# A change to a kernel

A Trainium2 kernel in Tile. Each change is traced through the code before it is run; then its result is given, and at the end why.

## The inputs

From the reference program:

~~~python
D_MODEL = 1024
BATCH = 1
SEQ = 256
DEPTH = 2
GRID_W = 64
CTX_LEN = 256
ROPE_BASE = 10000.0
N_MOD = 6
MLA_HEADS = 8
MLA_Q_RANK = 256
MLA_KV_RANK = 128
MLA_NOPE = 64
MLA_ROPE = 32
MLA_V = 64
MLA_SCALE = (MLA_NOPE + MLA_ROPE) ** -0.5
Q_BLOCK = 128
RET_HEADS = 8
RET_DK = 64
RET_DV = 64
RET_CHUNK = 128
DN_HEADS = 8
DN_DK = 128
DN_DV = 128
DN_CONV = 5
DN_CHUNK = 64
PEER_HEADS = 8
PEER_KEYS = 128
PEER_N = PEER_KEYS * PEER_KEYS
PEER_QDIM = 256
PEER_TOPK = 16
PEER_BLOCK = 128
DEEPNORM_ALPHA = (2 * DEPTH) ** 0.25
DEEPNORM_BETA = (8 * DEPTH) ** -0.25
N_EVEN = (DEPTH + 1) // 2
N_ODD = DEPTH // 2
AR_SIZES = (MLA_Q_RANK, MLA_KV_RANK, MLA_ROPE, RET_HEADS * RET_DK, RET_HEADS * RET_DK, RET_HEADS * RET_DV, RET_HEADS * RET_DV)
AR_IN = MLA_Q_RANK + MLA_KV_RANK + MLA_ROPE + 2 * RET_HEADS * RET_DK + 2 * RET_HEADS * RET_DV
AR_OUT = MLA_HEADS * MLA_V + RET_HEADS * RET_DV
DN_IN = 2 * DN_HEADS * DN_DK + 2 * DN_HEADS * DN_DV + 4 * DN_HEADS
~~~

The reference program's inputs, by name, type and shape:

~~~text
x: float32 [1, 256, 1024]
c: float32 [1, 1024]
ctx: float32 [1, 256, 1024]
c_ctx: float32 [1024]
ada_w: float32 [2, 1024, 6144]
ada_b: float32 [2, 6144]
ln1_g: float32 [2, 1024]
ln1_b: float32 [2, 1024]
ln2_g: float32 [2, 1024]
ln2_b: float32 [2, 1024]
ar_w_in: float32 [1, 1024, 2464]
mla_q_norm: float32 [1, 256]
mla_w_uq: float32 [1, 256, 768]
mla_kv_norm: float32 [1, 128]
mla_w_ukv: float32 [1, 128, 1024]
ret_gn_g: float32 [1, 512]
ar_w_out: float32 [1, 1024, 1024]
dn_w_in: float32 [1, 1024, 4128]
dn_conv: float32 [1, 5, 3072]
dn_a_log: float32 [1, 2, 8]
dn_dt_bias: float32 [1, 2, 8]
dn_norm_g: float32 [1, 128]
dn_w_out: float32 [1, 1024, 1024]
peer_w_q: float32 [2, 1024, 2048]
peer_k1: float32 [2, 8, 128, 128]
peer_k2: float32 [2, 8, 128, 128]
peer_u: float32 [2, 16384, 1024]
peer_v: float32 [2, 16384, 1024]
~~~

## The kernel

This version passes the check below. Parts that the changes do not touch are left out, as marked.

~~~python
# ... lines 1 to 6 stand in the diff
from concourse import mybir
F32 = mybir.dt.float32
F32R = mybir.dt.float32r
F16 = mybir.dt.float16
I32 = mybir.dt.int32
U32 = mybir.dt.uint32
AF = mybir.ActivationFunctionType
ALU = mybir.AluOpType
AX = mybir.AxisListType
PSUM = bass.MemoryType.PSUM
DRAM = bass.MemoryType.DRAM
P = 128
D = 1024
KD = D // P
T = 256
NTB = T // P
T2 = 2 * T
ALPHA = math.sqrt(2.0)
MLA_SCALE = 96.0 ** -0.5
NH = 8
NE = 128
TOPK = 16
OH = 16
WG = 32
# ... lines 31 to 36 stand in the diff
def _consts():
    c = {}
    c["ident"] = np.eye(P, dtype=np.float32)
    def rope(dim):
        n = dim // 4
        inv = 10000.0 ** (-np.arange(n, dtype=np.float64) / n)
        row = np.repeat(np.arange(T // 64), 64).astype(np.float64)
        col = np.tile(np.arange(64), T // 64).astype(np.float64)
        ang = np.concatenate([row[:, None] * inv, col[:, None] * inv], axis=-1)
        return np.cos(ang).T, np.sin(ang).T
    cos, sin = rope(32)
    cosf = np.concatenate([cos, cos])
    sinf = np.concatenate([-sin, sin])
    qt = np.zeros((P, 2 * T))
    qt[:64] = 1.0
    qt[64:96, :T] = 1.0
    qt[64:96, T:] = cosf
    qt[96:, T:] = sinf
    c["ropeq"] = qt.astype(np.float32)
    kt = np.zeros((P, 2 * T))
    kt[64:, :T] = 1.0
    kt[0:32, T:] = kt[32:64, T:] = sinf
    kt[64:96, T:] = kt[96:, T:] = cosf
    c["ropek"] = kt.astype(np.float32)
    cos, sin = rope(64)
    c["rcos"] = np.tile(np.concatenate([cos, cos]), (2, 1)).astype(np.float32)
    c["rsin"] = np.tile(np.concatenate([-sin, sin]), (2, 1)).astype(np.float32)
    perm = np.zeros((P, P), np.float32)
    for m in range(P):
        perm[(m // 64) * 64 + (m % 64 + 32) % 64, m] = 1.0
    c["perm"] = perm
    lg = np.log1p(-np.exp2(-5.0 - np.arange(NH)))[:, None, None]
    t = np.arange(T, dtype=np.float64)
    dself = np.exp(np.abs(t[None, :] - t[:, None])[None] * lg) * 0.125
    dctx = (np.exp((T + t[None, :] - t[:, None])[None] * lg) + np.exp((T - t[None, :] + t[:, None])[None] * lg)) * 0.125
    def lay(d):
        return np.ascontiguousarray(d.reshape(NH, NTB, P, T).transpose(0, 2, 1, 3)).astype(np.float32)
    c["dself"], c["dctx"] = lay(dself), lay(dctx)
    blk = np.zeros((P, P), np.float32)
    blk[:64, :64] = blk[64:, 64:] = 1.0 / 64
    c["blk"] = blk
    half = np.zeros((P, 2), np.float32)
    half[:64, 0] = half[64:, 1] = 1.0
    c["half"] = half
    i = np.arange(P)
    c["gt"] = (i[:, None] > i[None, :]).astype(np.float32)
    c["le"] = (i[:, None] <= i[None, :]).astype(np.float32)
    c["lt"] = (i[:, None] < i[None, :]).astype(np.float32)
    c["ge"] = (i[:, None] >= i[None, :]).astype(np.float32)
    q = i // 32
    c["own"] = (q[:, None] == np.arange(4)[None, :]).astype(np.float32)
    c["par"] = (q[:, None] % 2 == np.arange(2)[None, :]).astype(np.float32)
    c["nxt"] = np.stack([(q[:, None] + s == np.arange(4)[None, :]) & (q[:, None] % 2 == (1 - s) // 2) for s in (1, -1)], 1).astype(np.float32)
    return c
SMALL = {"ident": [P], "gt": [P], "le": [P], "lt": [P], "ge": [P], "own": [4], "par": [2], "nxt": [2, 4], "half": [2],
         "ada_c": [2, 6, KD], "ln_c": [2, 2, 2, KD], "q_norm": [2], "kv_norm": [1], "gn_g": [4],
         "dn_conv": [24, 5], "dn_al": [16], "dn_dt": [16], "dn_ng": [1]}
def _kmaj(w):
    k, n = w.shape
    return np.ascontiguousarray(w.reshape(k // P, P, n).transpose(1, 0, 2))
def _chunks(w):
    k, n = w.shape
    return np.ascontiguousarray(w.reshape(k // P, P, n // P, P).transpose(2, 1, 0, 3))
def _bcast(v):
    return np.ascontiguousarray(np.broadcast_to(v[None, :], (P, v.shape[0])))
def _cols(v):
    return np.ascontiguousarray(v.reshape(-1, P).T)
def layout(i):
    i = {k: np.asarray(v) for k, v in i.items()}
    a = {}
    x = np.concatenate([i["ctx"][0], i["x"][0]])
    a["x"] = np.ascontiguousarray(x.reshape(4, P, D).transpose(1, 0, 2))
    a["xT"] = _kmaj(np.ascontiguousarray(x.T))
    a["cc"] = np.ascontiguousarray(np.stack([_cols(i["c_ctx"]), _cols(i["c"][0])], -1))
    a["c_row"] = np.ascontiguousarray(np.broadcast_to(np.stack([i["c_ctx"], i["c"][0]]), (P, 2, D)))
    a["ada_w"] = np.ascontiguousarray(i["ada_w"][0, :, :2 * D].reshape(KD, P, 4, 512).transpose(2, 1, 0, 3))
    a["ada_t"] = np.ascontiguousarray(i["ada_w"].transpose(0, 2, 1).reshape(2, 6, KD, P, D))
    a["ada_c"] = np.ascontiguousarray(i["ada_b"].reshape(2, 6, KD, P).transpose(3, 0, 1, 2))
    for n in ("ln1_g", "ln1_b", "ln2_g", "ln2_b"):
        a[n] = np.stack([_bcast(i[n][l]) for l in range(2)])
    a["ln_c"] = np.ascontiguousarray(np.stack([np.stack([np.stack([_cols(i[f"ln{w}_{z}"][l]) for z in "gb"], 1) for w in (1, 2)], 1) for l in range(2)], 1))
    w = i["ar_w_in"][0]
    kr = w[:, 384:416]
    sw = np.concatenate([kr[:, 16:], kr[:, :16]], 1)
    wt = np.concatenate([w[:, :384], sw, sw, kr, kr, w[:, 416:1440], w[:, 1952:2464]], 1)
    a["ar_in"] = _chunks(wt)
    a["ar_rv"] = _kmaj(w[:, 1440:1952])
    uq = i["mla_w_uq"][0].reshape(256, NH, 96)
    r = uq[:, :, 64:]
    uq = np.concatenate([uq, r[:, :, 16:], r[:, :, :16]], -1)
    a["uq"] = _kmaj(uq.reshape(256, NH * P))
    ukv = i["mla_w_ukv"][0]
    a["uk"] = np.ascontiguousarray(ukv)
    a["uv"] = np.ascontiguousarray(ukv.reshape(P, NH, P)[:, :, 64:].reshape(P, 512))
    a["q_norm"] = _cols(i["mla_q_norm"][0])
    a["kv_norm"] = _cols(i["mla_kv_norm"][0])
    a["gn_g"] = _cols(i["ret_gn_g"][0])
    a["ar_out"] = _kmaj(i["ar_w_out"][0])
    w = i["dn_w_in"][0]
    a["dn_in"] = _chunks(w[:, :4096])
    a["dn_ab"] = _kmaj(w[:, 4096:])
    a["dn_conv"] = np.ascontiguousarray(i["dn_conv"][0].reshape(5, 24, P).transpose(2, 1, 0))
    a["dn_al"] = _bcast(i["dn_a_log"][0].reshape(16))
    a["dn_dt"] = _bcast(i["dn_dt_bias"][0].reshape(16))
    a["dn_ng"] = _cols(i["dn_norm_g"][0])
    a["dn_out"] = _kmaj(i["dn_w_out"][0])
    a["p_wq"] = np.stack([_chunks(i["peer_w_q"][l]) for l in range(2)])
    k12 = np.stack([i["peer_k1"], i["peer_k2"]], 2)
    a["p_k"] = np.ascontiguousarray(k12.transpose(0, 4, 1, 2, 3).reshape(2, P, 16, P))
    a["p_u"] = np.ascontiguousarray(i["peer_u"].reshape(2, NE, P, KD, P).transpose(0, 1, 4, 3, 2))
    a["p_v"] = np.ascontiguousarray(i["peer_v"].reshape(2, NE, P, D))
    a.update(_consts())
    a["small"] = np.concatenate([a.pop(n).reshape(P, -1) for n in SMALL], 1)
    return a
def weave(*gens, until=None, steps=1):
    live = list(gens)
    while live:
        for g in list(live):
            if next(g, live) is live:
# ... lines 156 to 170 stand in the diff
    def tile(self, shape, dtype, tag=None, **kw):
        pool, tag, bufs = self.other.get(tag, (self.pool, tag, kw.pop("bufs", None)))
        return pool.tile(shape, dtype, tag=tag, **{**kw, "bufs": bufs})
class Model:
    def __init__(self, nc, tc, a, dbg=None):
        self.nc, self.tc, self.a = nc, tc, a
        self.dbg = dbg or (lambda *x: None)
        self.n = 0
    def pool(self, es, name, bufs=1, space=None, side="left"):
        kw = {} if space is None else {"space": space}
        return es.enter_context(self.tc.tile_pool(name=name, bufs=bufs, side=side, reuse_waits="tile", **kw))
    def mm(self, out, l, r, start=True, stop=True):
        self.nc.tensor.matmul(out, l, r, start=start, stop=stop)
    def mm3(self, out, ls, rs, start, stop):
        m = self.mm
        m(out, ls[0], rs[0], start, False)
        m(out, ls[0], rs[1], False, False)
        m(out, ls[1], rs[0], False, stop)
    def split(self, pool, x, shape, tag, bufs=None, eng=None, hi_eng="act"):
        nc = self.nc
        self.n += 1
        hi = pool.tile(shape, F32R, tag=tag + "h", name=f"{tag}h{self.n}", bufs=bufs)
        lo = pool.tile(shape, F32R, tag=tag + "l", name=f"{tag}l{self.n}", bufs=bufs)
        if hi_eng == "act":
            nc.scalar.activation(hi, x, AF.Copy)
        else:
            nc.vector.tensor_copy(hi, x)
        (eng or nc.vector).tensor_sub(lo, x, hi.bitcast(F32))
        return hi, lo
    def consts(self, es):
        nc = self.nc
        p = self.const = self.pool(es, "const")
        small = p.tile([P, sum(int(np.prod(s)) for s in SMALL.values())], F32, name="small")
        nc.sync.dma_start(small, self.a["small"])
        self.c, at = {}, 0
        for n, s in SMALL.items():
            v = small[:, at:at + int(np.prod(s))]
            at += int(np.prod(s))
            if len(s) > 1:
                names = [f"d{i}" for i in range(len(s))]
                v = v.rearrange(f"p ({' '.join(names)}) -> p {' '.join(names)}", **dict(zip(names, s)))
            self.c[n] = v
        ones = p.tile([P, P], F32, name="c_ones")
        nc.vector.memset(ones, 1.0)
        self.c["ones"] = ones
        it = p.tile([P, P], F16, name="c_iota")
        nc.gpsimd.iota(it, pattern=[[1, P]], base=0, channel_multiplier=0, allow_small_or_imprecise_dtypes=True)
        self.c["iota"] = it
        for nm, v in (("e5", 1e-5), ("e6", 1e-6)):
            t = p.tile([P, 1], F32, name="c_" + nm)
            nc.vector.memset(t, v)
            self.c[nm] = t
        self.mod = {}
        for l in range(2):
            for m in range(6):
                self.mod[l, m] = p.tile([P, KD, 2], F32, name=f"mod{l}{m}")
    def ada_first(self, pool, ps, xT):
        nc = self.nc
        cc = pool.tile([P, KD, 2], F32, name="cc")
        nc.sync.dma_start(cc, self.a["cc"])
        nc.scalar.activation(cc, cc, AF.Silu)
        for m in range(2):
            rows = pool.tile([2, D], F32, tag="adar", name=f"adar{m}", bufs=1)
            for h in range(2):
                g = 2 * m + h
                o = ps.tile([P, 512], F32, tag="ps", name=f"adap{g}")
                for k0 in range(0, KD, 4):
                    w = pool.tile([P, 4, 512], F32, tag="adaw", name=f"adaw{g}{k0}", bufs=3)
                    nc.sync.dma_start(w, self.a["ada_w"][g, :, k0:k0 + 4, :])
                    for k in range(4):
                        self.mm(o[:2, :], cc[:, k0 + k, :], w[:, k, :], k0 + k == 0, k0 + k == KD - 1)
                nc.scalar.copy(rows[:, h * 512:(h + 1) * 512], o[:2, :])
                nc.scalar.dma_start(xT[:, 2 * g:2 * g + 2, :], self.a["xT"][:, 2 * g:2 * g + 2, :])
            o = ps.tile([P, KD, 2], F32, tag="ps", name=f"adat{m}")
            for k in range(KD):
                self.mm(o[:, k, :], rows[:, k * P:(k + 1) * P], self.c["ident"][:2, :2])
            b = self.c["ada_c"][:, 0, m, :].unsqueeze(2).broadcast_to([P, KD, 2])
            nc.vector.scalar_tensor_tensor(self.mod[0, m], o, float(m), b, ALU.add, ALU.add)
    def silu_rows(self, pool):
        t = pool.tile([P, 2, D], F32, name="c_row")
        self.nc.gpsimd.dma_start(t, self.a["c_row"])
        self.nc.scalar.activation(t, t, AF.Silu)
        self.crow = t
    def ada_unit(self, pool, l, m, k, streams):
        nc = self.nc
        self.n += 1
        w = pool.tile([P, D], F32, tag="adat", name=f"adat{l}{m}{k}", bufs=2)
        nc.sync.dma_start(w, self.a["ada_t"][l, m, k])
        for s in streams:
            j = pool.tile([P, D], F16, tag="adaj", name=f"adaj{l}{m}{k}{s}", bufs=1)
            acc = self.mod[l, m][:, k, s:s + 1]
            nc.vector.tensor_tensor_reduce(j, w, self.crow[:, s, :], op0=ALU.mult, op1=ALU.add, scale=1.0, scalar=self.c["ada_c"][:, l, m, k:k + 1], accum_out=acc)
            if m in (1, 4):
                nc.vector.tensor_scalar_add(acc, acc, 1.0)
    def gate_row(self, pool, ps, l, m, s):
        nc = self.nc
        t = pool.tile([P, D], F32, name=f"gate{l}{m}{s}")
        for h in range(2):
            o = ps.tile([P, 512], F32, tag="ps", name=f"adag{l}{m}{s}{h}")
            for k in range(4):
                self.row_bcast(pool, o[:, k * P:(k + 1) * P], self.mod[l, m][:, h * 4 + k, s:s + 1])
            nc.scalar.copy(t[:, h * 512:(h + 1) * 512], o)
        return t
    def row_bcast(self, pool, out, col):
        self.n += 1
        g = pool.tile([P, P], F32, tag="gcol", name=f"gcol{self.n}", bufs=3)
        self.nc.vector.tensor_scalar_mul(g, self.c["ones"], col)
        self.mm(out, g, self.c["ident"])
    def rstd(self, out, x, scale, eps):
        self.nc.scalar.activation(out, x, AF.Sqrt, bias=self.c[eps][:x.shape[0], :], scale=scale)
        self.nc.vector.reciprocal(out, out)
    def rstd_steps(self, pool, out, x, scale, eps, tag):
        nc, V = self.nc, self.nc.vector
        self.n += 1
        a, y, z = (pool.tile(out.shape, F32, tag=tag + n, name=f"{tag}{n}{self.n}", bufs=2) for n in "ayz")
# ... lines 286 to 293 stand in the diff
    def norm_rows(self, pool, l, which, tag=None):
        rows = []
        for z in "gb":
            t = pool.tile([P, D], F32, name=f"l{z}{l}{which}", **({"tag": tag, "bufs": 2} if tag else {}))
            self.nc.gpsimd.dma_start(t, self.a[f"ln{which}_{z}"][l])
            rows.append(t)
        return rows
    def gates(self, pool, ps, l, which, streams):
        return {s: self.gate_row(pool, ps, l, 2 if which == 1 else 5, s) for s in streams}
    def norm(self, pool, x, ys, gate, z=None):
        nc = self.nc
        self.n += 1
        n = self.n
        t = pool.tile([P, D], F32, tag="lnz", name=f"lnz{n}", bufs=2)
        st = pool.tile([P, 2, 6], F32, tag="lnst", name=f"lnst{n}", bufs=2)
        for h in range(2):
            sl = slice(h * 512, (h + 1) * 512)
            nc.vector.tensor_mul(t[:, sl], ys[h], gate[:, sl])
            if z is None:
                nc.vector.scalar_tensor_tensor(t[:, sl], x[:, sl], ALPHA, t[:, sl], ALU.mult, ALU.add)
            else:
                nc.vector.tensor_add(t[:, sl], t[:, sl], z[:, sl])
            nc.vector.bn_stats(st[:, h, :], t[:, sl])
        mv = pool.tile([P, 2], F32, tag="lnmv", name=f"lnmv{n}", bufs=2)
        nc.vector.bn_aggr(mv, st)
        rs = pool.tile([P, 2], F32, tag="lnrs", name=f"lnrs{n}", bufs=2)
        self.rstd(rs[:, :1], mv[:, 1:2], 1.0, "e5")
        nc.vector.scalar_tensor_tensor(rs[:, 1:], mv[:, 0:1], -1.0, rs[:, :1], ALU.mult, ALU.mult)
        nc.scalar.activation(x, t, AF.Identity, bias=rs[:, 1:], scale=rs[:, :1])
    def affine(self, eng, x, rows):
        eng.tensor_mul(x, x, rows[0])
        eng.tensor_add(x, x, rows[1])
    def modulate(self, pool, ps, l, m, x, s, hs, i0, ln):
        nc = self.nc
        sl = slice(i0 * P, (i0 + 2) * P)
        g, b = (self.c["ln_c"][:, ln[0], ln[1] - 1, z, :] for z in range(2))
        sc = pool.tile([P, KD], F32, tag="msc", name=f"msc{l}{m}{s}", bufs=2)
        sh = pool.tile([P, KD], F32, tag="msh", name=f"msh{l}{m}{s}", bufs=2)
        nc.vector.tensor_mul(sc, self.mod[l, m + 1][:, :, s], g)
        nc.vector.tensor_mul(sh, self.mod[l, m + 1][:, :, s], b)
        nc.vector.tensor_add(sh, sh, self.mod[l, m][:, :, s])
        for k in range(KD):
            self.n += 1
            o = ps.tile([P, 512], F32, tag="ps", name=f"xt{self.n}")
            for i in range(2):
                nc.tensor.transpose(o[:, i * P:(i + 1) * P], x[2 * s + i][:, k * P:(k + 1) * P], self.c["ident"])
            t = pool.tile([P, T], F32, tag="hf", name=f"hf{self.n}", bufs=3)
            nc.vector.tensor_scalar(t, o[:, :T], sc[:, k:k + 1], sh[:, k:k + 1], ALU.mult, ALU.add)
            nc.scalar.copy(hs[0][:, k, sl], t)
            (nc.gpsimd if k % 2 else nc.vector).tensor_sub(hs[1][:, k, sl], t, hs[0][:, k, sl].bitcast(F32))
    def norm_modulate(self, pool, ps, ln, mod, x, streams, ys, gates, hs, zs=None):
        l, m = mod
        def norms(s, y):
            for tb in (2 * s, 2 * s + 1):
                self.norm(pool, x[tb], y[tb], gates[s], zs and zs[tb])
        y = {2 * streams[0] + i: ys(2 * streams[0] + i) for i in range(2)}
        norms(streams[0], y)
        for i, s in enumerate(streams):
# ... lines 352 to 357 left out
    def mixer0(self, open_x, open_h):
        nc, a, c = self.nc, self.a, self.c
        es, eq, eh, ew, ep = (ExitStack() for _ in range(5))
# ... lines 361 to 494 left out
        with ExitStack() as e2:
# ... lines 496 to 502 left out
            weave(low(), pipe([key()] + [ret_proj(j) for j in range(4, 16)], 2), units())
            weave(ret_v())
# ... lines 505 to 625 left out
        rest = pipe([retain(hp) for hp in range(4)], 2)
        weave(pipe([attend(h) for h in range(NH)], 3), until=rest)
        ea.close()
        with ExitStack() as e2:
            p = self.pool(e2, "m0o", 1, side="right")
            w = []
            for k in range(KD):
# ... lines 633 to 635 left out
                next(rest, None)
            weave(rest)
# ... lines 638 to 651 left out
            rows = self.gates(p, ps, 0, 1, (0, 1))
# ... lines 653 to 660 left out
    def route(self, l, hs, parts, ps, first, pd, early):
# ... lines 662 to 666 left out
        V = p.tile([P, nb, NH, 2, TOPK], F32, name=f"V{l}")
        I = p.tile([P, nb, NH, 2, TOPK], U32, name=f"I{l}")
        SC = p.tile([P, nb, NH, TOPK], F32, name=f"SC{l}")
        J = p.tile([P, nb, NH, TOPK], U32, name=f"J{l}")
# ... lines 671 to 718 left out
        def choose(part):
            pr = pipe([project(part, j) for j in range(16)], 2)
            for _ in range(2 * AHEAD):
                next(pr)
                yield
            tp = chain.from_iterable(top(part, j) for j in range(16))
            while True:
# ... lines 726 to 731 left out
        gates, iT, gT = [None] * nb, [None] * nb, [None] * nb
        def decode(part):
            tbs = parts[part]
            n = len(tbs)
            M = n * NH * TOPK
            t0, u = slice(tbs[0], tbs[0] + n), f"{l}{part}"
            g = p.tile([P, n * NH, TOPK], F32, tag="g", bufs=min(2, len(parts)), name="g" + u)
            SCv = SC[:, t0].rearrange("p b h k -> p (b h) k")
            nc.vector.tensor_sub(g, SCv, SCv[:, :, 0:1].broadcast_to([P, n * NH, TOPK]))
            nc.scalar.activation(g, g, AF.Exp)
            gs = p.tile([P, n * NH], F32, tag="gs", bufs=min(2, len(parts)), name="gs" + u)
# ... lines 743 to 745 left out
            nc.vector.tensor_mul(g, g, gs.unsqueeze(2).broadcast_to([P, n * NH, TOPK]))
# ... lines 747 to 763 left out
            If = p.tile([P, n, NH, 2, TOPK], F16, tag="If", bufs=min(2, len(parts)), name="If" + u)
            nc.vector.tensor_copy(If, I[:, t0])
            for i, tb in enumerate(tbs):
                gates[tb] = g[:, i * NH:(i + 1) * NH, :], ra[:, i * P:(i + 1) * P], rb[:, i * P:(i + 1) * P], If[:, i]
        def slots(tb):
            t = f"{l}{tb}"
            g, ra, rb, If = gates[tb]
            tr = ps.tile([P, 512], F32, tag="ps", name="tr" + t)
            for n, r in enumerate((ra, rb)):
# ... lines 773 to 776 left out
                eh = eq.rearrange("p (h k) a -> p h k a", h=NH)
                nc.vector.tensor_tensor(eh, eh, If[:, :, n, :].unsqueeze(2).broadcast_to([P, NH, TOPK, 16]), ALU.mult)
# ... lines 779 to 821 left out
        for part, tbs in enumerate(parts):
            weave(work)
# ... lines 824 to 828 left out
            for _ in range(lead):
# ... lines 830 to 832 left out
            for i, tb in enumerate(tbs):
                if i + 1 < len(tbs):
                    slots(tbs[i + 1])
                weave(spread(tb, *SHARE[part + 1 == len(parts)]), until=work)
        weave(work)
        es.close()
        return wd
    class Dense:
# ... lines 841 to 844 left out
        def early(self, es, ps):
            self.pg = self.m.pool(es, f"gelu{self.l}", 1)
            return chain.from_iterable(self.act(c, ps, "ps") for c in range(self.ring))
# ... lines 848 to 860 left out
        def run(self, wd, done, pool, psa, psv, fill, sums=None, ready=None):
# ... lines 862 to 897 left out
            for c0 in [*range(0, NE - 2 * G, G), NE - 2 * G]:
                group = []
                for c in range(c0, c0 + G if c0 < NE - 2 * G else NE):
                    if c >= done:
                        weave(self.act(c, psa, "act", False))
# ... lines 903 to 918 left out
    def deltanet(self, hs, next_h, open_x, ahead, xt, ps):
# ... lines 920 to 926 left out
        vd = self.dram.tile([4, P, NH, P], F32, name="vd")
        p = self.pool(es, "dn", 1, side=side)
        kT = p.tile([P, NH, T2], F32, name="kT")
        sm = {n: p.tile([P, 4, 16], F32, name=n) for n in ("g", "beta", "negc", "sfx", "tot")}
        ew = ExitStack()
        pv = self.pool(ew, "dnv", 2)
# ... lines 933 to 938 left out
        def gates(pw, pv):
            w = pv.tile([P, KD, 32], F32, tag="wab", name="wab", bufs=1)
            nc.sync.dma_start(w, a["dn_ab"])
            ws = self.split(pv, w, [P, KD, 32], "ab", bufs=1)
            al, dt = c["dn_al"], c["dn_dt"]
            nc.scalar.activation(al, al, AF.Exp)
            nc.vector.tensor_scalar_mul(al, al, -1.0)
            xa, xb, y, t2 = (pw.tile([P, 4, 16], F32, name="sp" + n, bufs=1) for n in "abcd")
            o = ps.tile([P, 512], F32, tag="ps", name="abp")
            for k in range(KD):
                self.mm3(o[:32, :], (ws[0][:, k, :], ws[1][:, k, :]), (hs[0][:, k, :], hs[1][:, k, :]), k == 0, k == KD - 1)
            ab = pw.tile([32, 4, P], F32, name="abT", bufs=1)
            nc.scalar.copy(ab, o[:32, :].rearrange("p (b t) -> p b t", b=4))
            yield
            o = ps.tile([P, 4, 32], F32, tag="ps", name="abt")
            for tb in range(4):
                nc.tensor.transpose(o[:, tb, :], ab[:, tb, :], c["ident"][:32, :32])
            nc.vector.tensor_add(xa, o[:, :, :16], dt.unsqueeze(1).broadcast_to([P, 4, 16]))
            nc.scalar.activation(xb, o[:, :, 16:], AF.Exp, scale=-1.0)
            nc.vector.tensor_scalar_add(xb, xb, 1.0)
            nc.vector.reciprocal(sm["beta"], xb)
            nc.vector.tensor_scalar_mul(t2, xa, -1.0)
            nc.vector.tensor_tensor(y, xa, t2, ALU.min)
            nc.scalar.activation(y, y, AF.Exp)
            nc.vector.tensor_scalar_add(t2, y, 2.0)
            nc.vector.reciprocal(t2, t2)
            nc.vector.tensor_mul(y, y, t2)
            nc.vector.tensor_mul(t2, y, y)
            f = sm["g"]
            nc.vector.memset(f, 2.0 / 17)
            for n in range(15, 0, -2):
                nc.vector.tensor_mul(f, f, t2)
                nc.vector.tensor_scalar_add(f, f, 2.0 / n)
            nc.vector.tensor_mul(f, f, y)
            nc.vector.scalar_tensor_tensor(f, xa, 0.0, f, ALU.max, ALU.add)
            nc.vector.tensor_mul(f, f, al.unsqueeze(1).broadcast_to([P, 4, 16]))
            for _ in range(8):
                yield
            for n, (mf, mb) in (("negc", ("le", "ge")), ("sfx", ("gt", "lt")), ("tot", ("ones", "ones"))):
                o = ps.tile([P, 512], F32, tag="ps", name="ds" + n)
                ov = o[:, :64].rearrange("p (b u) -> p b u", b=4)
                for d, m in enumerate((mf, mb)):
                    self.mm(ov[:, :, d * 8:d * 8 + 8], c[m], sm["g"][:, :, d * 8:d * 8 + 8])
                nc.scalar.activation(sm[n], ov, AF.Exp)
            nc.vector.tensor_scalar_mul(sm["negc"], sm["negc"], -1.0)
        cw = c["dn_conv"]
        def heads(kind, h0, pool, bufs):
            n = f"{kind}{h0}"
            t0 = T if kind in (0, 3) else 0
            ns = 1 if kind in (0, 3) else 2
            N = T2 - t0
            nb = N // P
            if kind < 3:
                cv = pool.tile([P, 2, N], F32, tag="cv", name="cv" + n, bufs=bufs)
            for i in range(2):
                j = kind * 8 + h0 + i
                ws = weights(a["dn_in"][j], f"{j}")
                o = ps.tile([P, 512], F32, tag="ps", name=f"dz{j}")
                step = T if kind == 1 and h0 < 4 else N
                for s in range(0, N, step):
                    sl = slice(t0 + s, t0 + s + step)
                    for k in range(KD):
                        self.mm3(o[:, s:s + step], (ws[0][:, k, :], ws[1][:, k, :]), (hs[0][:, k, sl], hs[1][:, k, sl]), k == 0, k == KD - 1)
                if kind == 3:
                    t = pv.tile([P, N], F32, tag="gt", name=f"gt{j}", bufs=2)
                    nc.scalar.activation(t, o[:, :N], AF.Tanh, scale=0.5)
                    nc.vector.scalar_tensor_tensor(gT[:, h0 + i, :], t, 1.0, o[:, :N], ALU.add, ALU.mult)
                    yield
                    continue
                xp = pv.tile([P, 2, T + 4], F32, tag="xp", name=f"xp{j}")
                nc.vector.memset(xp[:, :, 0:2], 0.0)
                nc.vector.memset(xp[:, :, T + 2:], 0.0)
                nc.scalar.copy(xp[:, :ns, 2:T + 2], o[:, :N].rearrange("p (s t) -> p s t", s=ns))
                co = cv[:, i, :].rearrange("p (s t) -> p s t", s=ns)
                nc.scalar.activation(co, xp[:, :ns, 0:T], AF.Copy, scale=cw[:, j, 0:1])
                for q in range(1, 5):
                    nc.vector.scalar_tensor_tensor(co, xp[:, :ns, q:q + T], cw[:, j, q:q + 1], co, ALU.mult, ALU.add)
                if i == 0:
# ... lines 1017 to 1027 stand in the diff
                    for tb in range(4):
                        nc.tensor.transpose(o[:, tb, :], cv[:, i, tb * P:(tb + 1) * P], c["ident"])
                    nc.scalar.mul(st[:, i], o, 0.5)
                    nc.sync.dma_start(vd[:, :, h0 + i, :].rearrange("b p d -> p b d"), st[:, i])
# ... lines 1032 to 1037 stand in the diff
                    self.mm(o[:, i * nb + tb:i * nb + tb + 1], sq[:, i, tb * P:(tb + 1) * P], c["ones"][:, :1])
            r = pv.tile([P, 2, nb], F32, tag=f"r{nb}", name="dr" + n, bufs=3)
            self.rstd_steps(pv, r, o[:, :2 * nb].rearrange("p (i b) -> p i b", i=2), 1.0, 4e-6, f"r{nb}")
            yield
            for i in range(2):
                h = h0 + i
                o = ps.tile([P, 512], F32, tag="ps", name=f"qb{n}{i}")
                for tb in range(nb):
                    self.row_bcast(pv, o[:, tb * P:(tb + 1) * P], r[:, i, tb:tb + 1])
                if kind == 0:
                    nc.vector.scalar_tensor_tensor(qT[:, h, :], cv[:, i, :], P ** -0.5, o[:, :T], ALU.mult, ALU.mult)
                else:
                    nc.vector.tensor_mul(kT[:, h, :], cv[:, i, :], o)
        def decay(pool, tg, h0, d, n, tag, bufs):
            mr, ml = (("le", "gt"), ("ge", "lt"))[d]
            u = slice(d * 8 + h0, d * 8 + h0 + 4)
            rg = pool.tile([P, 4, P], F32, tag="rg", name="rg" + n, bufs=2)
            nc.gpsimd.tensor_tensor(rg, c[mr].unsqueeze(1).broadcast_to([P, 4, P]), sm["g"][:, tg, u].unsqueeze(2).broadcast_to([P, 4, P]), ALU.mult)
            o = ps.tile([P, 512], F32, tag="ps", name="gd" + n)
            self.mm(o, c[ml], rg.rearrange("p u i -> p (u i)"))
            E = pool.tile([P, 4, P], F32, tag=tag, name="E" + n, bufs=bufs)
            nc.scalar.activation(E, o.rearrange("p (u i) -> p u i", u=4), AF.Exp)
            nc.gpsimd.tensor_mul(E, E, c[mr].unsqueeze(1).broadcast_to([P, 4, P]))
            return E, rg
        class Inverse:
            pass
        def inv_rows(I, h0):
            I.sc1 = self.dram.tile([32, P, 32], F32, name=f"sc1{h0}")
            I.sc2 = self.dram.tile([32, P, 32], F32, name=f"sc2{h0}")
            for tg in range(4):
                tsl = slice(tg * P, (tg + 1) * P)
                es4 = [decay(pi, tg, h0, d, f"{tg}{h0}{d}", "E", 2)[0] for d in range(2)]
                yield
                kk = ps.tile([P, 4, P], F32, tag="ps", name=f"kk{tg}{h0}")
                for i in range(4):
                    self.mm(kk[:, i, :], kT[:, h0 + i, tsl], kT[:, h0 + i, tsl])
                for d in range(2):
                    for i in range(4):
                        ui = d * 8 + h0 + i
                        nc.vector.scalar_tensor_tensor(I.BT[:, tg, d * 4 + i, :], kk[:, i, :], sm["beta"][:, tg, ui:ui + 1], es4[d][:, i, :], ALU.mult, ALU.mult)
                dg = pi.tile([P, 8, 32], F32, tag="dg", name=f"dg{tg}{h0}", bufs=2)
                db = pi.tile([P, 4, 32], F32, tag="db", name=f"db{tg}{h0}", bufs=2)
                for b in range(4):
                    sl = slice(b * 32, b * 32 + 32)
                    nc.scalar.copy(dg[sl, :4], I.BT[sl, tg, :4, sl])
                    nc.scalar.copy(db[sl], I.BT[sl, tg, 4:, sl])
                nc.vector.transpose(dg[:, 4:].rearrange("p u c -> p (u c)"), db.rearrange("p u c -> p (u c)"))
                nc.sync.dma_start(I.sc1[tg * 8:(tg + 1) * 8].rearrange("u p c -> p u c"), dg)
                yield
        def inv_solve(I, h0):
            L = pi.tile([P, 32, 32], F32, tag="sv", name=f"L{h0}", bufs=5)
            nc.sync.dma_start(L.rearrange("p r c -> p (r c)"), I.sc1.rearrange("m (b r) c -> (m b) (r c)", b=4))
            Tt = pi.tile([P, 32, 32], F32, tag="sv", name=f"Tt{h0}", bufs=5)
            nc.gpsimd.memset(Tt, 0.0)
            nc.gpsimd.memset(Tt.rearrange("p r c -> p (r c)")[:, ::33], 1.0)
            tm = pi.tile([P, 32, 32], F32, tag="sv", name=f"tm{h0}", bufs=5)
            for b in range(31):
                n, m = b + 1, 31 - b
                tv = tm.rearrange("p r c -> p (r c)")[:, :n * m].rearrange("p (r c) -> p r c", r=n)
                nc.vector.tensor_tensor(tv, L[:, b:b + 1, b + 1:].broadcast_to([P, n, m]), Tt[:, :n, b:b + 1].broadcast_to([P, n, m]), ALU.mult)
                nc.vector.tensor_sub(Tt[:, :n, b + 1:], Tt[:, :n, b + 1:], tv)
                if b % 3 == 2:
                    yield
            nc.sync.dma_start(I.sc2.rearrange("m (b r) c -> (m b) (r c)", b=4), Tt.rearrange("p r c -> p (r c)"))
            r1 = I.r1 = pi.tile([P, 4, 8, 32], F32, tag="sv", name=f"r1{h0}", bufs=5)
            nc.sync.dma_start(r1.rearrange("p b u c -> p (b u) c"), I.sc2.rearrange("m p c -> p m c"))
            yield
            yield
            r2 = I.r2 = pi.tile([P, 4, 8, 32], F32, tag="sv", name=f"r2{h0}", bufs=5)
            nc.vector.transpose(r2.rearrange("p b u c -> p (b u c)"), r1.rearrange("p b u c -> p (b u c)"))
        def inv_join(I, h0, tg, d):
            TD, TX = ((I.r2, I.r1)[z][:, tg, d * 4:d * 4 + 4, :] for z in (d, 1 - d))
            BT = I.BT[:, tg, d * 4:d * 4 + 4, :]
            u0 = d * 8 + h0
            u = slice(u0, u0 + 4)
            n = f"{h0}{tg}{d}"
            def ji(b, w):
                j, i = slice(b, b + w), slice(b + w, b + 2 * w)
                return (i, j) if d else (j, i)
            def spread(out, x, mask):
                w = mask.shape[1]
                nc.vector.tensor_tensor(out.rearrange("p u (b c) -> p u b c", c=32), x, mask.unsqueeze(1).unsqueeze(3).broadcast_to([P, 4, w, 32]), ALU.mult)
            O = pj.tile([P, 4, P], F32, tag="O", name="O" + n, bufs=4)
            spread(O, BT.rearrange("p u (b c) -> p u b c", c=32), c["nxt"][:, d, :])
            spread(X[:, tg, u, :], TX.unsqueeze(2).broadcast_to([P, 4, 4, 32]), c["own"])
            TC = pj.tile([P, 4, 64], F32, tag="TC", name="TC" + n, bufs=6)
            spread(TC, TD.unsqueeze(2).broadcast_to([P, 4, 2, 32]), c["par"])
            yield
            Y = pj.tile([P, 4, 32], F32, tag="Y", name="Y" + n, bufs=3)
            o = ps.tile([P, 4, 32], F32, tag="ps", name="y" + n)
            for q in range(4):
                self.mm(o[:, q, :], O[:, q, :], TD[:, q, :])
            nc.scalar.copy(Y, o)
            yield
            o = ps.tile([P, 4, P], F32, tag="ps", name="x" + n)
            o2 = ps.tile([P, 4, 32], F32, tag="ps", name="t" + n)
            for q in range(4):
                self.mm(o2[:, q, :], X[:, tg, u0 + q, :], Y[:, q, :])
                self.mm(o[:32, q, :], Y[:, q, :], X[:, tg, u0 + q, :])
            for b in (0, 64):
                j, i = ji(b, 32)
                cc = slice(32, 64) if d else slice(0, 32)
                nc.vector.tensor_scalar_mul(TC[i, :, cc], o2[i, :, :], -1.0)
                nc.scalar.mul(X[j, tg, u, i], o[:32, :, i], -1.0)
            yield
            j, i = ji(0, 64)
            Y = pj.tile([P, 4, 64], F32, tag="Y2", name="Z" + n, bufs=3)
            o = ps.tile([P, 4, 64], F32, tag="ps", name="yy" + n)
            for q in range(4):
                self.mm(o[i, q, :], BT[j, q, i], TC[j, q, :])
            nc.scalar.copy(Y[i], o[i])
            yield
            o = ps.tile([P, 4, 64], F32, tag="ps", name="xx" + n)
            for q in range(4):
                self.mm(o[j, q, :], Y[i, q, :], X[i, tg, u0 + q, i])
            nc.scalar.mul(X[j, tg, u, i], o[j], -1.0)
        def joins(I, h0):
            return pipe([inv_join(I, h0, tg, d) for tg in range(4) for d in range(2)], 6)
# ... lines 1156 to 1167 stand in the diff
        ew.close()
        h = next_h()
        ex = ExitStack()
        pc = self.pool(ex, "dnc", 1)
        S = pc.tile([P, 16, P], F32, name="S")
        X = pc.tile([P, 4, 16, P], F32, name="X")
        def queries(tb, h0):
            tg = 2 + tb
            es4 = []
            for d in range(2):
                n = f"q{tb}{h0}{d}"
                u = slice(d * 8 + h0, d * 8 + h0 + 4)
                E, rg = decay(px, tg, h0, d, n, "E", 3)
                es4.append(E)
                o = ps.tile([P, 512], F32, tag="ps", name="gr" + n)
                self.mm(o, c["ones"], rg.rearrange("p u i -> p (u i)"))
                nc.scalar.activation(QD[:, tb, u, :], o.rearrange("p (u i) -> p u i", u=4), AF.Exp)
                nc.gpsimd.tensor_mul(QD[:, tb, u, :], QD[:, tb, u, :], qT[:, h0:h0 + 4, tb * P:(tb + 1) * P])
                yield
            qk = ps.tile([P, 4, P], F32, tag="ps", name=f"qk{tb}{h0}")
            for i in range(4):
                self.mm(qk[:, i, :], kT[:, h0 + i, tg * P:(tg + 1) * P], qT[:, h0 + i, tb * P:(tb + 1) * P])
            for d in range(2):
                u = slice(d * 8 + h0, d * 8 + h0 + 4)
                nc.vector.tensor_mul(AT[:, tb, u, :], qk, es4[d])
            yield
        def recur(s, d, h0):
            for step in range(NTB):
                tb = step if d == 0 else NTB - 1 - step
                tg = 2 * s + tb
                tsl = slice(tg * P, (tg + 1) * P)
                u0 = d * 8 + h0
                u = slice(u0, u0 + 4)
                n = f"{s}{step}{d}{h0}"
                zero = s == 0 and step == 0
                last = s == 1 and step == NTB - 1
                if not last:
                    o = ps.tile([P, 4, P], F32, tag="ps", name="kt" + n)
                    for q in range(4):
                        nc.tensor.transpose(o[:, q, :], kT[:, h0 + q, tsl], c["ident"])
                    kd = pc.tile([P, 4, P], F32, tag="kd", name="kd" + n, bufs=4)
                    nc.vector.tensor_mul(kd, o, sm["sfx"][:, tg, u].unsqueeze(2).broadcast_to([P, 4, P]))
                vt = pc.tile([P, 4, P], F32, tag="vt", name="vt" + n, bufs=4)
                nc.sync.dma_start(vt, vd[tg, :, h0:h0 + 4, :])
                if zero:
                    R = vt
                else:
                    o = ps.tile([P, 4, P], F32, tag="ps", name="ks" + n)
                    for q in range(4):
                        self.mm(o[:, q, :], kT[:, h0 + q, tsl], S[:, u0 + q, :])
                    R = pc.tile([P, 4, P], F32, tag="R", name="R" + n, bufs=3)
                    for q in range(4):
                        nc.vector.scalar_tensor_tensor(R[:, q, :], o[:, q, :], sm["negc"][:, tg, u0 + q:u0 + q + 1], vt[:, q, :], ALU.mult, ALU.add)
                    yield
                o = ps.tile([P, 4, P], F32, tag="ps", name="tr" + n)
                for q in range(4):
                    self.mm(o[:, q, :], X[:, tg, u0 + q, :], R[:, q, :])
                vn = pc.tile([P, 4, P], F32, tag="vn", name="vn" + n, bufs=4)
# ... lines 1226 to 1249 left out
        weave(inv_solve(IB, 4), until=ja, steps=2)
        weave(ja)
        weave(joins(IB, 4), *[recur(0, d, 0) for d in range(2)])
        ei.close()
        ex2 = ExitStack()
        oT = self.pool(ex2, "dnot", 1, side=side).tile([P, NH, T], F32, name="oT")
# ... lines 1256 to 1258 left out
        weave(*[recur(0, d, 4) for d in range(2)], pipe([queries(tb, h0) for h0 in (0, 4) for tb in range(NTB)], 2))
        weave(*[recur(1, d, h0) for h0 in (0, 4) for d in range(2)])
# ... lines 1261 to 1270 left out
        yh = po.tile([P, NH, T], F32R, name="yh", bufs=1)
        yl = po.tile([P, NH, T], F32R, name="yl", bufs=1)
        gate = self.gates(pn, ps, 1, 1, (1,))
# ... lines 1274 to 1303 left out
        weave(pipe([gated(h) for h in range(0, NH, 2)], 3))
# ... lines 1305 to 1309 left out
def build(nc, tc, a, out, dbg=None, upto="all"):
    es = ExitStack()
    with es:
# ... lines 1313 to 1356 left out
        def prepare():
            ea.close()
            kept.update(m.gates(m.pool(ed, "ln0", 1, side="right"), psm, 0, 2, (0, 1)))
# ... lines 1360 to 1384 left out
        with ed:
# ... lines 1386 to 1394 left out
            gates = m.gates(pn, psm, 1, 2, (1,))
# ... lines 1396 to 1400 left out
            for tb in range(2):
                m.norm(pn, x[2 + tb], last(tb), gates[1])
# ... lines 1403 to 1407 left out
def kernel(**inputs):
    import concourse.bacc as bacc
    from concourse.bass_utils import run_bass_kernel_spmd
    nc = bacc.Bacc("TRN2", target_bir_lowering=False, num_devices=1)
    arrays = layout(inputs)
    aps = {n: nc.dram_tensor(n, v.shape, mybir.dt.from_np(v.dtype), kind="ExternalInput").ap() for n, v in arrays.items()}
    out = nc.dram_tensor("out_0_dram", (T, D), F32, kind="ExternalOutput").ap()
# ... lines 1415 to 1418 left out
~~~

## The check

Each version is built for the chip and then run in the instruction-level simulator with its race detector on. The run must end, and the outputs must be finite and agree with the reference within bounds. A version can fail by a data race, a semaphore race, a deadlock, NaN or inf, wrong values, a read of memory that it has not written, or a refusal by the build. The simulator fills memory that was never written with NaN and refuses most reads of bytes that still belong to an earlier tile. Tile gives a tile its slot at its first write; tiles of one tag take their slots in the order in which the code first writes them, while other ready work may be reordered; a deadlock over slots is found when the kernel is built.

## Change 1, to the kernel above

~~~diff
--- before.py
+++ after.py
@@ -1,6 +1,6 @@
 import math
 from contextlib import ExitStack
-from itertools import chain
+from itertools import chain, count
 import numpy as np
 import concourse.bass as bass
 import concourse.tile as tile
@@ -31,6 +31,7 @@
 WC = 4
 EARLY = 14
 LEAD = 15
+KLEAD = 18
 SHARE = (4, 13), (5, 12)
 SB = 2
 AHEAD = 1
@@ -156,15 +157,21 @@
                 live.remove(g)
         for _ in range(steps if until is not None else 0):
             next(until, None)
-def pipe(gens, width):
+def pipe(gens, width, every=1):
     gens, live = list(gens), []
-    while gens or live:
-        if gens and len(live) < width:
+    for n in count():
+        if not gens and not live:
+            return
+        if gens and len(live) < width and n % every == 0:
             live.append(gens.pop(0))
         for g in live[::-1]:
             if next(g, live) is live:
                 live.remove(g)
             yield
+def after(n, gen):
+    for _ in range(n):
+        yield
+    yield from gen
 class Tags:
     def __init__(self, pool, **other):
         self.pool, self.other = pool, other
@@ -286,8 +293,8 @@
         V.tensor_scalar(a, x, scale, eps, ALU.mult, ALU.add)
         V.tensor_single_scalar(z.bitcast(U32), a.bitcast(U32), 1, ALU.logical_shift_right)
         V.tensor_scalar(y.bitcast(U32), z.bitcast(U32), -1.0, float(0x5F3759DF), ALU.mult, ALU.add)
-        for i in range(4):
-            o = out if i == 3 else y
+        for i in range(3):
+            o = out if i == 2 else y
             V.tensor_mul(z, y, y)
             V.scalar_tensor_tensor(z, z, -0.5, a, ALU.mult, ALU.mult)
             V.scalar_tensor_tensor(o, z, 1.5, y, ALU.add, ALU.mult)
@@ -1017,11 +1024,12 @@
                     yield
             if kind == 3:
                 return
+            yield
             t = pv.tile([P, 2, N], F32, tag="sq", name="dth" + n, bufs=2)
             nc.scalar.activation(t, cv, AF.Tanh, scale=0.5)
             nc.vector.scalar_tensor_tensor(cv, t, 1.0, cv, ALU.add, ALU.mult)
-            yield
             if kind == 2:
+                yield
                 st = pv.tile([P, 2, 4, P], F32, tag="sq", name="vst" + n, bufs=2)
                 for i in range(2):
                     o = ps.tile([P, 4, P], F32, tag="ps", name=f"dtr{n}{i}")
@@ -1032,6 +1040,7 @@
                 return
             sq = pv.tile([P, 2, N], F32, tag="sq", name="dsq" + n, bufs=2)
             nc.scalar.activation(sq, cv, AF.Square)
+            yield
             o = ps.tile([P, 512], F32, tag="ps", name="dss" + n)
             for i in range(2):
                 for tb in range(nb):
@@ -1156,12 +1165,12 @@
         IA, IB = Inverse(), Inverse()
         with ExitStack() as ek:
             pk = self.pool(ek, "dnk", 1, side=side)
-            weave(pipe([heads(1, h0, pk, 4) for h0 in range(0, NH, 2)], 4), gates(pk, pv))
+            rest = pipe([heads(kind, h0, pv, 3) for kind in (3, 2, 0) for h0 in range(0, NH, 2)], 3, 2)
+            weave(pipe([heads(1, h0, pk, 4) for h0 in range(0, NH, 2)], 4, 2), gates(pk, pv), until=after(KLEAD, rest))
         ei = ExitStack()
         pi = self.pool(ei, "dni", 1, side=side)
         for I, h0 in ((IA, 0), (IB, 4)):
             I.BT = pi.tile([P, 4, 8, P], F32, name=f"BT{h0}")
-        rest = pipe([heads(kind, h0, pv, 3) for kind in (3, 2, 0) for h0 in range(0, NH, 2)], 3)
         weave(inv_rows(IA, 0), until=rest, steps=1)
         weave(inv_solve(IA, 0), inv_rows(IB, 4), until=rest, steps=1)
         weave(rest)
~~~

### Trace

**Step 1. The hunks in order.**
- Import `count`; new constant `KLEAD = 18`.
- `pipe` gains `every`: a new generator joins only on ticks with `n % every == 0`. New `after(n, gen)`: n empty yields, then `yield from gen`.
- `rstd_steps`: 4 Newton rounds become 3, with the final write to `out` at `i == 2`.
- `heads`: a yield moves ahead of the `dth` tanh for all kinds but 3; kind 2 keeps one before `vst`; kinds 0 and 1 gain one between `sq` and the `dss` matmuls. Touched: tag `sq` (2 slots) in `pv`, PSUM tag `ps`.
- Driver: `rest` (kinds 3, 2, 0) is created before the key weave and passed as `until=after(KLEAD, rest)`. The key pipe becomes width 4, every 2. The old creation of `rest` after `ei` is removed. `rest` is used again in two weaves and in `weave(rest)`.

**Step 2. Does `pipe` still terminate and run everything?**
`for n in count()` returns when `gens` and `live` are both empty. With `every=2`, n=0 admits generator 0, n=1 admits none, n=2 admits generator 1. If `live` empties on an odd n, the loop passes to the next n without a yield and admits one. With `every=1`, the condition is always true, so the other callers see the old order. `pipe` itself is sound.

**Step 3. Three Newton rounds.**
The bit-trick seed is off by about 3.4e-2 relative. Each round maps e to about 1.5 e²: 1.8e-3, then 4.6e-6, then about 3e-11, below fp32 rounding. `o = out if i == 2 else y` matches `range(3)`, so `out` is written. No loss of accuracy follows.

**Step 4. Tag `sq` with two slots.**
Segments of a kind 1 generator are: s1 ends at the `i == 0` yield; s2 ends at the new yield after `i == 1`; s3 writes `dth`, updates `cv`, writes `dsq`; s4 does the `dss` matmuls and `rstd_steps`; s5 does the row broadcasts. Only `dsq` lives across a yield, from s3 to s4. Admission every second tick puts the next generator two segments behind, so it reaches s3 while this one is in s5, after the matmuls that read `dsq` were emitted. At s3 of the follower both slots have their readers already in the code. No slot cycle. Kind 2 writes `vst` in s4 after its `dth` was read in s3, so it closes likewise.

**Step 5. How many rounds does the key weave run?**
`range(0, NH, 2)` gives h0 = 0, 2, 4, 6: four generators. Each has four yields (`i == 0`, before `dth`, after `sq`, after `rstd_steps`), hence five `next` calls, the fifth ending it. `pipe` yields after every call, including the ending one: 4 × 5 = 20 yields. The ticks are:
- n=0: g0 s1.
- n=1: g0 s2.
- n=2: g1 s1, g0 s3.
- n=3: g1 s2, g0 s4.
- n=4: g2 s1, g1 s3, g0 s5 (ends).
- Later ticks repeat until g3 ends at n=10.

`weave` calls the pipe once a round, so round 21 finds it exhausted. `gates` has 1 + 8 yields and ends in round 10. `next(until, None)` runs in each of the 21 rounds, the last included, since it stands inside `while live`.

**Step 6. What does `after(KLEAD, rest)` do in 21 calls?**
Calls 1 to 18 return from `for _ in range(n): yield`. Call 19 enters `yield from gen` and drives `rest`:
- call 19: n=0, `heads(3, 0)` i=0, writes `gT` head 0.
- call 20: n=1, the same generator i=1, writes `gT` head 1.
- call 21: n=2, `heads(3, 2)` is admitted and goes first because of `live[::-1]`; it writes `gT` head 2.

Then `weave` returns with the `after` object suspended inside `yield from`.

**Step 7. Who owns the suspended `after` object?**
It was made in the argument list and has no other name. Once `weave` returns, its last reference goes and Python closes a suspended generator being destroyed. Closing a generator suspended in `yield from` first closes the inner iterator. The inner iterator is `rest`. Question: does the name `rest` still held by `deltanet` protect it? It keeps the object alive but not its frame running: `close()` raises GeneratorExit at the `yield` in `pipe`, nothing there catches it, and the generator is finished. Had the key weave taken 18 rounds or fewer, `after` would have been in its own counting loop and `rest` untouched; 21 > 18 rules that out.

**Step 8. What happens to the later uses of `rest`?**
`weave(inv_rows(IA, 0), until=rest, steps=1)`: `next(rest, None)` returns None at once and silently. The same holds for the `inv_solve(IA, 0), inv_rows(IB, 4)` weave. `weave(rest)`: `next(g, live) is live` is true in the first round, so it is removed. No Python error is raised. Lost work:
- kind 3: `gT` heads 3 to 7.
- kind 2: all four generators, so every `nc.sync.dma_start(vd[:, :, h0 + i, :]...)`.
- kind 0: all four, so every write of `qT[:, h, :]`.

`kT` is complete, since its generators ran directly in the key pipe.

**Step 9. Who reads these bytes?**
`recur(0, d, 0)` issues `nc.sync.dma_start(vt, vd[tg, :, h0:h0 + 4, :])`. `vd` is `self.dram.tile([4, P, NH, P], ...)`, and the only printed write is the one inside kind 2. So the first `vt` load reads DRAM that nothing wrote. With `zero`, `R = vt` goes straight to a matmul. Later, `queries` reads `qT[:, h0:h0 + 4, ...]` in `nc.gpsimd.tensor_mul` and in the `qk` matmuls, also without kind 0's writes. The gated output, in left-out lines, would use `gT`; those reads are not traced.
Whether the tile layer objects at build to a tile that never got a slot, or the simulator meets NaN-filled bytes, both are a read of memory never written. NaN outputs would only be the consequence.

**Step 10. Space and engine rules.**
`pv` and `pk` were both open during the key phase before, tags and buffer counts in `pv` are unchanged, and no new tile shape appears. No instruction has a new operand kind. Nothing here competes with the finding.

**Step 11. Weighing.**
The closing of `rest` depends on no schedule; it happens while the program is generated. Three of its steps are emitted and the remainder dropped, so `vd` has readers without a writer, and the readers of `qT` lack kind 0's writes. The forecast is failure by a read of never-written memory, met first at `vd` or `qT`. A builder refusal of the slotless tile or reported NaN are the lesser alternatives.

Verdict before the run: it reads memory that it has not written, or goes out of bounds (chance of passing: 4 in 100).

### Result

The version produced NaN or inf.

~~~text
NonfiniteError: vd_16175 has 65536 nan elements, 100%
~~~

## Trying a fix

Step 7 found the fault: destroying the suspended `after` object closes `rest` through `yield from gen`. The message's `vd_16175`, 65536 nan elements, 100%, is the unwritten `vd` of steps 8 and 9. A repair must let the delay wrapper end without closing the pipe still in use.

~~~diff
--- before.py
+++ after.py
@@ -172,5 +172,6 @@
     for _ in range(n):
         yield
-    yield from gen
+    for _ in gen:
+        yield
 class Tags:
     def __init__(self, pool, **other):
~~~

A plain `for` drops only its reference to the inner generator, and the name `rest` keeps that one suspended. Its later weaves then write the remaining `gT` heads, all of `vd` and `qT`. The 18 delay calls stay. New exposure is the previously dropped work: `cv` has three slots for at most three live generators, and the two `sq` slots are freed before the follower's writes. Left-out weight tags and pool space remain the smaller risk. Chance of passing: 88 in 100.

The patched version passed the check.

The run confirms the cause and the patch; the patched version was not run on a chip. The patch cures the fault: `for _ in gen` lets the wrapper be dropped without closing `rest`, and the later weaves finish it. It adds no order and keeps `KLEAD`, the early start and every other hunk, none of which a run tested alone. Holding the wrapper by name in the driver until `rest` is finished would also do.

## Why change 1 failed

The deciding rule is Python's, applied to the code: closing a generator suspended in `yield from` closes the inner one, while one suspended in a `for` body only lets go of its iterator. The earlier kernel made `rest` after the key weave, with no wrapper to die.

A chip would be harmed too (not run): the stores are absent from the program, so the load would fetch whatever that DRAM held.

The trace in hindsight. The forecast was right in cause: unwritten `vd`. The checker reported it as NaN, which step 11 had placed among "the lesser alternatives", while step 9 had counted NaN-filled bytes met by the simulator as "a read of memory never written" and spoken of NaN only in the outputs; the NaN was reported in `vd` itself. Step 7 decided the case by asking who owns the wrapper; steps 5 and 6 supplied the condition, and their counts hold. The failing run settles that the build accepted the program and that `vd` was met, where step 11 left "`vd` or `qT`" open. Step 9 left the readers of `gT` in unprinted lines untraced. The patched version passed with the dropped work restored, so the check found no second fault behind the first.

To carry over. When a change wraps a shared generator with `yield from`, check whether the wrapper can be closed or dropped while suspended inside the inner generator, and whether later `next(g, None)` calls would hide the loss. Then list the stores that vanish and their readers.
